# Hybrid block: forget-gated attention, gated causal convolution, output projection and MLP

A Trainium2 kernel in raw Bass, and a series of changes to it. Each change is traced through the code, then its result is given.

SP streams each weight chunk into a four-slot ring `raw`; ScalarE rounds it into the two-slot `w_hi` and the Vector engine puts the remainder into `w_lo`. PE multiplies these with high and low parts of the activations, three products per 128-row tile, accumulates in PSUM, and counts finished chunks on `s_mm`. One loop computes the gated inputs of the convolution, a second runs the head pairs with attention interleaved between projection chunks and convolution taps, and later loops do the output projections and the MLP. GpSimd builds the constants and passes the decay rows through DRAM. Every hand-over between engines is ordered by a counting semaphore, and a chunk's index gives the counts that `s_raw`, `s_hi`, `s_lo` and `s_mm` are awaited at.

## The inputs

The reference program's inputs, by name, type and shape:

~~~text
x: float32 [1, 512, 1024]
meta_tokens: float32 [16, 1024]
norm_mix_gain: float32 [1, 1024]
w_in: float32 [1, 1024, 7184]
b_forget: float32 [1, 16]
w_attn_out: float32 [1, 1024, 1024]
b_glu: float32 [1, 2048]
conv_dw_w: float32 [1, 31, 1024]
conv_dw_b: float32 [1, 1024]
conv_ln_gain: float32 [1, 1024]
conv_ln_bias: float32 [1, 1024]
w_conv_out: float32 [1, 1024, 1024]
b_conv_out: float32 [1, 1024]
w_out: float32 [1, 1024, 1024]
norm_mlp_gain: float32 [1, 1024]
w_mlp_up: float32 [1, 1024, 4096]
w_mlp_down: float32 [1, 4096, 1024]
final_norm_gain: float32 [1024]
~~~

## The kernel

This version passes the check below. Parts that the changes do not touch are left out, as marked.

~~~python
from contextlib import ExitStack
import concourse.bass as bass
from concourse import mybir
F32 = mybir.dt.float32
F32R = mybir.dt.float32r
ALU = mybir.AluOpType
ACT = mybir.ActivationFunctionType
AX_X = mybir.AxisListType.X
P = 128
D = 1024
KT = D // P
NT = 512
META = 16
T = NT + META
H = 16
HD = 64
PAIRS = H // 2
QT = NT // P
TAPS = 31
HALF = T // 2
FF = 4 * D
BLOCKS = FF // D
RMS_EPS = 1e-6
LN_EPS = 1e-5
MASKED = -1.0e30
O_Q, O_K, O_V, O_F = 0, D, 2 * D, 3 * D
O_GLU = O_F + H
O_GA = O_GLU + 2 * D
O_GC = O_GA + D
PAD = TAPS - 1 - META
UW = PAD + T
TAPS_EARLY = 7
TAPS_LATE = TAPS - TAPS_EARLY
RAW = 4
SPLIT = 2
N_F = 0
N_GLU = 1
N_PAIR = N_GLU + 2 * KT
N_GC = N_PAIR + 4 * PAIRS
N_AO = N_GC + KT
N_CO = N_AO + KT
N_WO = N_CO + KT
N_MLP = N_WO + KT
N_ALL = N_MLP + 2 * KT * BLOCKS
R_BGV = TAPS
R_BGS = TAPS + 1
R_CB = TAPS + 2
R_LG = TAPS + 3
R_LB = TAPS + 4
R_CO = TAPS + 5
R_G2 = TAPS + 6
NR = TAPS + 7
def build(nc, x, meta_tokens, norm_mix_gain, w_in, b_forget, w_attn_out, b_glu, conv_dw_w, conv_dw_b,
          conv_ln_gain, conv_ln_bias, w_conv_out, b_conv_out, w_out, norm_mlp_gain, w_mlp_up,
          w_mlp_down, final_norm_gain, out):
    ds = bass.ds
    with ExitStack() as ctx:
        def sb(name, shape, dt=F32):
            return ctx.enter_context(nc.sbuf_tensor(name, shape, dt))
        def sem(name):
            return ctx.enter_context(nc.semaphore(name))
# ... lines 62 to 94 left out
        with ExitStack() as pairs_only:
            k_a, k_b, q_a, q_b = (pairs_only.enter_context(nc.sbuf_tensor(name, [P, 2, 2, width], F32R))
# ... lines 97 to 100 left out
        decay_dram = nc.dram_tensor("decay_dram", (2, H * T), F32R, kind="Internal").ap()
        pj = ctx.enter_context(nc.psum_tensor("pj", [P, 2, 1024], F32))
        pS = ctx.enter_context(nc.psum_tensor("pS", [P, 1024], F32))
        pTO = ctx.enter_context(nc.psum_tensor("pTO", [P, 1024], F32))
# ... lines 105 to 121 left out
        def count(k, it=None, per=0):
            return k if it is None else it * per + k
        def wait(eng, signal, k, it=None, per=0):
            if it is None and k <= 0:
                return
            assert k > 0
            eng.wait_ge(signal, count(k, it, per))
        def par(row, m):
            return prm[:, ds(m * NR + row, 1)]
        def feat(buf, m):
            return buf[:, ds(m * NT, NT)]
        def feat_in(buf, m):
            return buf[:, ds(m * T, NT)]
        def conv_gate(m):
            return u[:, ds(m * UW, NT)]
        AT = 512 - HALF
        def prod(c, width=NT):
            return pj[:, c % 2, AT:AT + T] if width == T else pj[:, c % 2, 0:NT]
        def y_psum(t):
            return (pS[:, :], pTO[:, :], pj[:, 0, :], pj[:, 1, :])[t]
        def in_cols(buf, t):
            view = buf[:, :].rearrange("p (m t) -> p m t", t=T)
            return view[:, :, 0:META] if t == QT else view[:, :, META + t * P:META + (t + 1) * P]
        def in_psum(t):
            if t == QT:
                return pS[:, 0:KT * META].rearrange("p (m t) -> p m t", t=META)
            return y_psum(t).rearrange("p (m t) -> p m t", t=P)
        def scores(q):
            nk = META + P * (q + 1)
            at = (0, 512, 0, AT)[q]
            return pS[:, at:at + nk]
# ... lines 153 to 165 left out
        s_g1 = sem("s_g1")
        s_again = sem("s_again")
        s_x = [sem(f"s_x{t}") for t in range(QT + 1)]
        s_par = sem("s_par")
        s_bf = sem("s_bf")
        s_const = sem("s_const")
        s_constr = sem("s_constr")
        s_one = sem("s_one")
        s_pT = sem("s_pT")
        s_prm = sem("s_prm")
        s_ss = sem("s_ss")
        s_sd = sem("s_sd")
        s_rstd = sem("s_rstd")
        s_xs = sem("s_xs")
        s_xT = sem("s_xT")
        s_inhi = sem("s_inhi")
        s_inlo = sem("s_inlo")
        s_rT = sem("s_rT")
        s_res = sem("s_res")
# ... lines 185 to 243 left out
        def _(sp):
            def load(src, c, it=None, per=4):
                if it is not None or c >= RAW:
                    wait(sp, s_hi, c - RAW + 1, it, per)
                    wait(sp, s_lo, c - RAW + 1, it, per)
                sp.dma_start(raw[:, c % RAW, :].rearrange("p (k n) -> p k n", n=P), src).then_inc(s_raw[c % RAW], 16)
            def columns(w, col, rows=None):
                src = w[0][:, ds(col, P)] if rows is None else w[0][rows, ds(col, P)]
                return src.rearrange("(k p) n -> p k n", p=P)
            for t in range(QT):
                sp.dma_start(x_tok[:, t, :], x[0, t * P:(t + 1) * P, :]).then_inc(s_x[t], 16)
            load(columns(w_in, O_F), N_F)
            for c in range(3):
                load(columns(w_in, O_GLU + (1 - c % 2) * D + c // 2 * P), N_GLU + c)
            load(columns(w_in, O_GLU + P), N_GLU + 3)
            with sp.Fori(0, KT // 2 - 1) as it:
                for c in range(4):
                    load(columns(w_in, it * (2 * P) + (O_GLU + (1 - c % 2) * D + (c // 2 + 2) * P)),
                         N_GLU + 4 + c, it)
            with sp.Fori(1, PAIRS + 1) as i:
                for c, o in enumerate((O_V, O_Q, O_K, O_GA)):
                    load(columns(w_in, i * P + (o - P)), N_PAIR - 4 + c, i)
            with sp.Fori(0, KT // 4) as it:
                for j in range(4):
                    load(columns(w_in, it * (4 * P) + (O_GC + j * P)), N_GC + j, it)
            for first, w in ((N_AO, w_attn_out), (N_CO, w_conv_out), (N_WO, w_out)):
                if w is w_out:
                    sp.wait_ge(s_clo, KT)
                    sp.dma_start(x_again, x[0].rearrange("(t p) d -> p t d", p=P)).then_inc(s_again, 16)
                with sp.Fori(0, KT // 4) as it:
                    for j in range(4):
                        load(columns(w, it * (4 * P) + j * P), first + j, it)
            with sp.Fori(0, BLOCKS) as b:
                for j in range(KT):
                    load(columns(w_mlp_up, b * D + j * P), N_MLP + j, b, 2 * KT)
                for j in range(KT):
                    load(columns(w_mlp_down, j * P, ds(b * D, D)), N_MLP + KT + j, b, 2 * KT)
            sp.wait_ge(s_mix, KT)
            sp.dma_start(gain_bc, final_norm_gain.partition_broadcast(P)).then_inc(s_gain, 16)
            for t in range(QT):
                sp.wait_ge(s_y4, t + 1)
                sp.dma_start(out[0, t * P:(t + 1) * P, :], y_tok[:, t, :]).then_inc(s_out, 16)
            sp.wait_ge(s_out, 16 * QT)
        @block.gpsimd
        def _(pool):
            nc.gpsimd.memset(ident[:, :], 0.0).then_inc(s_const, 1)
            nc.gpsimd.memset(mask[:, :], 0.0).then_inc(s_const, 1)
            nc.gpsimd.memset(ones[:, :], 1.0).then_inc(s_const, 1)
            nc.gpsimd.memset(mean_w[:, :], 1.0 / D).then_inc(s_const, 1)
            nc.gpsimd.memset(eps_rms[:, :], RMS_EPS).then_inc(s_const, 1)
            nc.gpsimd.memset(eps_ln[:, :], LN_EPS).then_inc(s_const, 1)
            pool.wait_ge(s_const, 6)
            nc.gpsimd.affine_select(out=ident[:, :], in_=ident[:, :], compare_op=ALU.not_equal, fill=1.0,
                                    base=0, pattern=[[-1, P]], channel_multiplier=1).then_inc(s_const, 1)
            nc.gpsimd.affine_select(out=mask[:, :], in_=mask[:, :], compare_op=ALU.is_ge, fill=MASKED,
                                    base=0, pattern=[[-1, P]], channel_multiplier=1).then_inc(s_const, 1)
            pool.wait_ge(s_f, 9)
            for part in range(2):
                pool.dma_start(decay_dram[part, :].rearrange("(h t) -> h t", t=T),
                               dec_rows[:, part, :]).then_inc(s_decw, 16)
            pool.wait_ge(s_decw, 32)
            def rows(pair, slot):
                pool.dma_start(k_b[HD:HD + 2, slot, :, :].rearrange("p h t -> p (h t)"),
                               decay_dram[:, ds(pair * (2 * T), 2 * T)]).then_inc(s_dec[slot], 16)
            rows(0, 0)
            rows(1, 1)
            with pool.Fori(0, PAIRS // 2 - 1) as it:
                for slot in range(2):
                    pool.wait_ge(s_S, it * 16 + 8 * (slot + 1))
                    rows(it * 2 + (slot + 2), slot)
        @block.scalar
        def _(act):
            A = nc.scalar.activation
            def high(c, it=None, per=4):
                wait(act, s_raw[c % RAW], 16 * (c // RAW + 1), it, 16 * per // RAW)
                wait(act, s_mm, c - SPLIT + 1, it, per)
                A(w_hi[:, c % SPLIT, :], raw[:, c % RAW, :], ACT.Copy).then_inc(s_hi, 1)
            act.dma_start(x_meta, meta_tokens[:, :]).then_inc(s_x[QT], 16)
            act.dma_start(gain_in, norm_mix_gain[0].partition_broadcast(P)).then_inc(s_g1, 16)
            for r0, rows, src in ((0, TAPS, conv_dw_w[0]), (R_BGV, 2, b_glu[0].rearrange("(a d) -> a d", d=D)),
                                  (R_CB, 1, conv_dw_b), (R_LG, 1, conv_ln_gain), (R_LB, 1, conv_ln_bias),
                                  (R_CO, 1, b_conv_out), (R_G2, 1, norm_mlp_gain)):
                act.dma_start(prow[r0:r0 + rows, :], src).then_inc(s_par, 16)
            act.dma_start(bf[:, :], b_forget.rearrange("a h -> h a")).then_inc(s_bf, 16)
            act.wait_ge(s_const, 6)
            def token_root(i, t):
                n = P if t < QT else META
                src = x_tok[:, t, :] if t < QT else x_meta
                act.wait_ge(s_x[t], 16)
                wait(act, s_ss, i)
                A(junk[0:n, 0:D], src, ACT.Square, accum_out=ss[0:n, t:t + 1]).then_inc(s_ss, 1)
                act.wait_ge(s_ss, i + 1)
                A(sd[0:n, t:t + 1], ss[0:n, t:t + 1], ACT.Sqrt, bias=eps_rms[0:n, :], scale=1.0 / D).then_inc(s_sd, 1)
            def in_high(i, t):
                act.wait_ge(s_xT, i + 1)
                A(in_cols(in_hi, t), in_psum(t), ACT.Copy).then_inc(s_inhi, 1)
            token_root(0, QT)
            for i in range(QT):
# ... lines 342 to 344 left out
            high(0)
            in_high(2, 2)
            in_high(3, QT)
            in_high(4, 3)
            high(1)
            act.wait_ge(s_const, 8)
            A(ident_r[:, :], ident[:, :], ACT.Copy).then_inc(s_constr, 1)
            A(mask_r[:, :], mask[:, :], ACT.Copy).then_inc(s_constr, 1)
            act.wait_ge(s_pT, 1)
            A(prm[:, :], pS[:, 512:512 + KT * NR], ACT.Copy).then_inc(s_prm, 1)
            act.wait_ge(s_prm, 1)
            act.wait_ge(s_f, 2)
            A(f_e, f_e, ACT.Abs).then_inc(s_f, 1)
            act.wait_ge(s_f, 3)
            A(f_e, f_e, ACT.Exp, scale=-1.0).then_inc(s_f, 1)
            act.wait_ge(s_f, 4)
            A(f_e, f_e, ACT.Ln, bias=ones[0:H, 0:1]).then_inc(s_f, 1)
            with act.Fori(0, KT // 2) as it:
                for j in range(2):
                    m = it * 2 + j
                    high(N_GLU + 2 * j + 1, it)
                    act.wait_ge(s_mm, it * 4 + (N_GLU + 2 * j + 1))
                    act.wait_ge(s_u, it * 2 + (j + 1))
                    A(vT[:, :], prod(N_GLU + 2 * j, T), ACT.Sigmoid, bias=par(R_BGS, m)).then_inc(s_sig, 1)
                    high(N_GLU + 2 * j + 2, it)
            act.wait_ge(s_f, 7)
            A(dec_rows[:, 0, :], f_m, ACT.Copy).then_inc(s_f, 1)
            def softmax(s, k, it=None):
                U = 8 * k + s
                wait(act, s_max, U + 1, it, 16)
                wait(act, s_T, U - 1, it, 16)
                nk = META + P * (s % QT + 1)
                A(prob[:, s % 2, 0:nk], scores(s % QT), ACT.Exp, bias=nmax[:, s:s + 1],
                  accum_out=rsum[:, s:s + 1]).then_inc(s_exp, 1)
            def probs_real(s, k, it=None):
                U = 8 * k + s
                wait(act, s_T, U + 1, it, 16)
                wait(act, s_pv, U - 1, it, 16)
                nr = P * (s % QT + 1)
                A(pT_meta[:, s % 2, :], pO7[0:META, 0:P], ACT.Copy).then_inc(s_pm, 1)
                A(pT[:, s % 2, 0:nr], pT6[:, 0:nr], ACT.Copy).then_inc(s_pr, 1)
            def out_high(k, it=None):
                wait(act, s_oT, k + 1, it, 2)
                A(feat(mid_hi, count(k, it, 2)), pT6, ACT.Copy).then_inc(s_ohi, 1)
            def pair_step(s, k, it=None):
                c = N_PAIR + 4 * k + s // 2
                if s % 2 == 0 and c > N_PAIR:
                    wait(act, s_mm, c, it, 8)
                if s == 0 and k > 0:
                    A(feat(ga, count(k - 1, it, 2)), prod(c - 1), ACT.Copy).then_inc(s_gev, 1)
                if s == 2:
                    wait(act, s_vT, 2 * k, it, 4)
                    A(vT[:, :], prod(c - 1, T), ACT.Copy).then_inc(s_vev, 1)
                if s in (4, 6):
                    dst, width, scale, done = (q_a, NT, HD ** -0.5, s_qh) if s == 4 else (k_a, T, 1.0, s_kh)
                    for h in range(2):
                        A(dst[0:HD, k % 2, h, :], prod(c - 1, width)[h * HD:(h + 1) * HD, :], ACT.Copy,
                          scale=scale).then_inc(done, 1)
                attention_step(s, k, it)
                if s == 4:
                    wait(act, s_qh, 2 * k + 2, it, 4)
                    A(q_b[0:HD, k % 2, :, :], q_a[0:HD, k % 2, :, :].bitcast(F32), ACT.Copy).then_inc(s_dup, 1)
                if s == 6:
                    wait(act, s_kh, 2 * k + 2, it, 4)
                    A(k_a[HD:P, k % 2, :, :], k_a[0:HD, k % 2, :, :].bitcast(F32), ACT.Copy).then_inc(s_dup, 1)
                if s % 2 == 0:
                    high(c + 1, it, 8)
                if s == 4:
                    wait(act, s_vT, 2 * k + 1, it, 4)
                    A(v_real[:, k % 2, :], pT6, ACT.Copy).then_inc(s_v, 1)
                if s == 5:
                    wait(act, s_vT, 2 * k + 2, it, 4)
                    A(v_meta[:, k % 2, :], pT6[0:META, 0:P], ACT.Copy).then_inc(s_v, 1)
            def attention_step(s, k, it=None):
                if 1 <= k <= PAIRS:
                    softmax(s, k - 1, it)
                if s == 0 and k >= 2:
                    probs_real(7, k - 2, it)
                if s > 0 and 1 <= k <= PAIRS:
                    probs_real(s - 1, k - 1, it)
                if s == 2 and k >= 2:
                    out_high(k - 2, it)
            for k in range(2):
                for s in range(8):
                    pair_step(s, k)
            with act.Fori(0, PAIRS // 2 - 1) as it:
                for k in (2, 3):
                    for s in range(8):
                        pair_step(s, k, it)
            for k in (PAIRS, PAIRS + 1):
                for s in range(8):
                    c = N_PAIR + 4 * k + s // 2
                    if s % 2 == 0:
                        act.wait_ge(s_mm, c)
                        if c == N_GC:
                            A(feat(ga, KT - 1), prod(c - 1), ACT.Copy).then_inc(s_gev, 1)
                        else:
                            act.wait_ge(s_conv, KT * TAPS)
                            A(conv_gate(c - 1 - N_GC), prod(c - 1), ACT.Copy).then_inc(
                                s_gev if c < N_AO - 1 else s_ev, 1)
                    attention_step(s, k)
                    if s % 2 == 0:
                        high(c + 1)
                    if k > PAIRS and s == 2:
                        act.wait_ge(s_mu, 1)
                        A(bc[:, 0, :], pS[:, 0:NT], ACT.Copy).then_inc(s_mus, 1)
                    if k > PAIRS and 3 <= s <= 6:
                        for m in (2 * s - 6, 2 * s - 5):
# ... lines 453 to 455 left out
            act.wait_ge(s_var, KT)
            A(bc[:, 1, :], pS[:, NT:2 * NT], ACT.Sqrt, bias=eps_ln[:, :]).then_inc(s_lsd, 1)
            act.wait_ge(s_mm, N_AO)
            A(conv_gate(KT - 1), prod(N_AO - 1), ACT.Copy).then_inc(s_ev, 1)
            act.wait_ge(s_ev, 2)
            def conv_high(m):
                act.wait_ge(s_s, m + 1)
                A(feat_in(in_hi, m), feat(cv, m), ACT.Copy).then_inc(s_chi, 1)
            for m in range(KT):
                high(N_AO + m + 1)
                A(feat(ga, m), feat(ga, m), ACT.Sigmoid).then_inc(s_gas, 1)
                act.wait_ge(s_t, m + 1)
                A(pT[:, m % 2, :], feat(cv, m), ACT.Identity, bias=par(R_LB, m), scale=par(R_LG, m)).then_inc(s_y, 1)
                A(prob[:, m % 2, 0:NT], feat(cv, m), ACT.Sigmoid, bias=par(R_LB, m), scale=par(R_LG, m)).then_inc(s_y, 1)
                A(conv_gate(m), conv_gate(m), ACT.Sigmoid).then_inc(s_gcs, 1)
                if m:
# ... lines 472 to 487 left out
            def mlp(k, it=None):
                for j in range(KT):
# ... lines 490 to 496 left out
                    wait(act, s_hf, KT * k + j + 1, it, KT)
                    A(feat(mid_hi, j), prob[:, j % 2, 0:NT], ACT.Copy).then_inc(s_fhi, 1)
                for j in range(KT):
                    c = N_MLP + 2 * KT * k + KT + j
# ... lines 501 to 506 left out
            for t in range(QT):
# ... lines 508 to 510 left out
                act.wait_ge(s_yss, t + 1)
                A(sd[:, t:t + 1], ss[:, t:t + 1], ACT.Sqrt, bias=eps_rms[:, :], scale=1.0 / D).then_inc(s_ysd, 1)
        @block.vector
        def _(dve):
            V = nc.vector
            def low(c, it=None, per=4):
                wait(dve, s_hi, c + 1, it, per)
                V.tensor_tensor(w_lo[:, c % SPLIT, :], raw[:, c % RAW, :], w_hi[:, c % SPLIT, :].bitcast(F32),
                                ALU.subtract).then_inc(s_lo, 1)
            V.memset(f_one, 1.0).then_inc(s_one, 1)
            V.memset(q_b[HD:HD + 2, :, :, :].bitcast(F32), 1.0).then_inc(s_one2, 1)
            dve.wait_ge(s_g1, 16)
            def scale_tokens(i, t):
                n = P if t < QT else META
                dve.wait_ge(s_sd, i + 1)
                V.reciprocal(rstd[0:n, t:t + 1], sd[0:n, t:t + 1]).then_inc(s_rstd, 1)
                dve.wait_ge(s_rstd, i + 1)
                V.scalar_tensor_tensor(out=xs_tok[:, t, :] if t < QT else xs_meta,
                                       in0=x_tok[:, t, :] if t < QT else x_meta, scalar=rstd[0:n, t:t + 1],
                                       in1=gain_in[0:n, :], op0=ALU.mult, op1=ALU.mult).then_inc(s_xs, 1)
            def in_low(i, t):
                dve.wait_ge(s_inhi, i + 1)
                V.tensor_tensor(in_cols(in_lo, t), in_psum(t), in_cols(in_hi, t).bitcast(F32),
                                ALU.subtract).then_inc(s_inlo, 1)
            scale_tokens(0, QT)
            for i in range(QT):
                scale_tokens(i + 1, i)
                if i >= 2:
                    in_low(i - 2, i - 2)
            low(0)
            in_low(2, 2)
            in_low(3, QT)
            in_low(4, 3)
            low(1)
            dve.wait_ge(s_prm, 1)
            dve.wait_ge(s_xs, QT + 1)
            V.memset(u[:, :].rearrange("p (m t) -> p m t", t=UW)[:, :, 0:PAD], 0.0).then_inc(s_u, 1)
            dve.wait_ge(s_mm, N_F + 1)
            dve.wait_ge(s_bf, 16)
            V.tensor_scalar(f_e, prod(N_F, T)[0:H, :], bf[:, :], None, ALU.add).then_inc(s_f, 1)
            V.tensor_scalar(f_m, prod(N_F, T)[0:H, :], bf[:, :], 0.0, ALU.add, ALU.min).then_inc(s_f, 1)
            low(2)
            dve.wait_ge(s_f, 5)
            V.tensor_tensor(f_l, f_e, f_m, ALU.subtract).then_inc(s_f, 1)
# ... lines 555 to 557 left out
            def tap(j, m, done):
                dst = feat(cv, m)
                src = u[:, ds(m * UW + j, NT)]
                if j == 0:
                    V.tensor_scalar(dst, src, par(0, m), par(R_CB, m), ALU.mult, ALU.add).then_inc(s_conv, 1)
                else:
                    dve.wait_ge(s_conv, done)
                    V.scalar_tensor_tensor(out=dst, in0=src, scalar=par(j, m), in1=dst, op0=ALU.mult,
                                           op1=ALU.add).then_inc(s_conv, 1)
            with dve.Fori(0, KT // 2) as it:
                for jj in range(2):
                    m = it * 2 + jj
                    g = N_GLU + 2 * jj
                    low(g + 2, it)
                    dve.wait_ge(s_mm, it * 4 + (g + 2))
                    dve.wait_ge(s_sig, it * 2 + (jj + 1))
                    V.scalar_tensor_tensor(out=u[:, ds(m * UW + PAD, T)], in0=prod(g + 1, T), scalar=par(R_BGV, m),
                                           in1=vT[:, :], op0=ALU.add, op1=ALU.mult).then_inc(s_u, 1)
                    dve.wait_ge(s_u, it * 2 + (jj + 2))
                    for j in range(TAPS_EARLY):
                        if j == 3:
                            low(g + 3, it)
                        tap(j, m, it * (2 * TAPS_EARLY) + (jj * TAPS_EARLY + j))
            dve.wait_ge(s_f, 8)
            V.tensor_tensor(dec_rows[:, 1, :], f_m, dec_rows[:, 0, :].bitcast(F32), ALU.subtract).then_inc(s_f, 1)
            def row_max(s, k, it=None):
                U = 8 * k + s
                wait(dve, s_S, U + 1, it, 16)
                V.tensor_reduce(nmax[:, s:s + 1], scores(s % QT), AX_X, ALU.max, negate=True).then_inc(s_max, 1)
            def sum_reciprocal(s, k, it=None):
                U = 8 * k + s
                wait(dve, s_exp, U + 1, it, 16)
                V.reciprocal(rinv[:, s:s + 1], rsum[:, s:s + 1]).then_inc(s_rinv, 1)
            def head_out(s, k, it=None):
                U = 8 * k + s
                wait(dve, s_pv, U + 1, it, 16)
                wait(dve, s_rinv, U + 1, it, 16)
                at = (s % QT) * P + (s // QT) * HD
                V.tensor_scalar(o_sb[:, k % 2, at:at + HD], pO7[:, P:P + HD], rinv[:, s:s + 1], None,
                                ALU.mult).then_inc(s_o, 1)
            LATE = [len(range(s, TAPS_LATE, 8)) for s in range(8)]
            def taps(s, k, it, first, last):
                for i in range(first, last):
                    j = TAPS_EARLY + i
                    m = count(k, it, 2)
                    tap(j, m, count(KT * TAPS_EARLY + TAPS_LATE * k + i, it, 2 * TAPS_LATE))
            def attention_step(s, k, it=None):
                if 1 <= k <= PAIRS:
                    row_max(s, k - 1, it)
                if s in (4, 6) and k < PAIRS:
                    c = N_PAIR + 4 * k + s // 2 - 1
                    hi, dst, rows, width, scale, ready, done = (
                        (q_a, q_a, slice(HD, P), NT, HD ** -0.5, s_qh, s_ql) if s == 4 else
                        (k_a, k_b, slice(0, HD), T, 1.0, s_kh, s_kl))
                    for h in range(2):
                        wait(dve, ready, 2 * k + 2, it, 4)
                        V.scalar_tensor_tensor(out=dst[rows, k % 2, h, :], in0=prod(c, width)[h * HD:(h + 1) * HD, :],
                                               scalar=scale, in1=hi[0:HD, k % 2, h, :].bitcast(F32), op0=ALU.mult,
                                               op1=ALU.subtract).then_inc(done, 1)
                t0 = sum(LATE[:s])
                if k < PAIRS:
                    taps(s, k, it, t0, t0 + 1)
                before = (7, k - 2) if s == 0 else (s - 1, k - 1)
                has = k >= 2 if s == 0 else 1 <= k <= PAIRS
                if has:
                    sum_reciprocal(*before, it)
                if k < PAIRS:
                    taps(s, k, it, t0 + 1, t0 + LATE[s])
                if has:
                    head_out(*before, it)
                if s == 2 and k >= 2:
                    wait(dve, s_ohi, k - 1, it, 2)
                    V.tensor_tensor(feat(mid_lo, count(k - 2, it, 2)), pT6,
                                    feat(mid_hi, count(k - 2, it, 2)).bitcast(F32), ALU.subtract).then_inc(s_olo, 1)
            def pair_step(s, k, it=None):
                c = N_PAIR + 4 * k + s // 2
                attention_step(s, k, it)
                if s % 2 == 0 and c > N_PAIR:
                    low(c + 1, it, 8)
            for k in range(2):
                for s in range(8):
                    pair_step(s, k)
            with dve.Fori(0, PAIRS // 2 - 1) as it:
                for k in (2, 3):
                    for s in range(8):
                        pair_step(s, k, it)
            for k in (PAIRS, PAIRS + 1):
# ... lines 645 to 653 left out
            def silu(m):
                dve.wait_ge(s_y, 2 * m + 2)
                V.tensor_tensor(feat(cv, m), pT[:, m % 2, :], prob[:, m % 2, 0:NT], ALU.mult).then_inc(s_s, 1)
                dve.wait_ge(s_chi, m + 1)
                V.tensor_tensor(feat_in(in_lo, m), feat(cv, m), feat_in(in_hi, m).bitcast(F32),
                                ALU.subtract).then_inc(s_clo, 1)
            for m in range(KT):
# ... lines 661 to 663 left out
                if m:
                    silu(m - 1)
                dve.wait_ge(s_mm, c + 1)
                dve.wait_ge(s_gas, m + 1)
                V.tensor_tensor(feat(ga, m), prod(c), feat(ga, m), ALU.mult).then_inc(s_ev, 1)
            silu(KT - 1)
            with dve.Fori(0, KT // 4) as it:
                for j in range(4):
                    m = it * 4 + j
                    c = N_CO + j
                    low(c + 1, it)
                    dve.wait_ge(s_mm, it * 4 + (c + 1))
                    dve.wait_ge(s_gcs, m + 1)
                    V.scalar_tensor_tensor(out=pT[:, j % 2, :], in0=prod(c), scalar=par(R_CO, m), in1=conv_gate(m),
# ... lines 678 to 697 left out
            def mlp(k, it=None):
# ... lines 699 to 711 left out
                for j in range(KT):
# ... lines 713 to 715 left out
                    wait(dve, s_mm, c + 1, it, 2 * KT)
                    V.tensor_tensor(feat(res, j), prod(c), feat(res, j), ALU.add).then_inc(s_acc, 1)
            mlp(0)
            with dve.Fori(0, BLOCKS - 2) as it:
# ... lines 720 to 722 left out
            for t in range(QT):
                dve.wait_ge(s_ysd, t + 1)
                V.reciprocal(rstd[:, t:t + 1], sd[:, t:t + 1]).then_inc(s_yr, 1)
                dve.wait_ge(s_yr, t + 1)
                V.scalar_tensor_tensor(out=y_tok[:, t, :], in0=y_psum(t), scalar=rstd[:, t:t + 1], in1=gain_bc,
                                       op0=ALU.mult, op1=ALU.mult).then_inc(s_y4, 1)
        @block.tensor
        def _(pe):
            mm = nc.tensor.matmul
            def chunk(c, part, parts, rhs_hi, rhs_lo, width=NT, first=None):
                stride = T if rhs_hi is in_hi else NT
                full = width == T
                base = META if c < N_AO and not full else 0
                total = 3 * KT
                for i in range(total * part // parts, total * (part + 1) // parts):
                    kt, what = divmod(i, 3)
                    if first is not None and what == 0:
                        first(kt)
                    wt = (w_hi, w_hi, w_lo)[what][:, c % SPLIT, kt * P:(kt + 1) * P]
                    src = (rhs_hi, rhs_lo, rhs_hi)[what]
                    flags = dict(start=i == 0, stop=i == total - 1)
                    if full:
                        for h in range(2):
                            last = mm(prod(c, T)[:, h * HALF:(h + 1) * HALF], wt,
                                      src[:, kt * T + h * HALF:kt * T + (h + 1) * HALF], **flags)
                    else:
                        at = kt * stride + base
                        last = mm(prod(c), wt, src[:, at:at + NT], **flags)
                if part == parts - 1:
                    last.then_inc(s_mm, 1)
            def begin(c, it=None, per=4):
                wait(pe, s_lo, c + 1, it, per)
                wait(pe, s_ev, c - N_AO + 1, it, per)
            pe.wait_ge(s_const, 8)
            for i, t in enumerate((0, 1, 2, QT, 3)):
                pe.wait_ge(s_xs, t + 2 if t < QT else 1)
                if t == QT:
                    pe.wait_ge(s_inlo, 1)
                for m in range(KT):
                    src = xs_tok[:, t, m * P:(m + 1) * P] if t < QT else xs_meta[:, m * P:(m + 1) * P]
                    n = P if t < QT else META
                    last = nc.tensor.transpose(in_psum(t)[:, m, :], src, ident[0:n, 0:n])
                last.then_inc(s_xT, 1)
            pe.wait_ge(s_par, 16 * 7)
            for m in range(KT):
                last = nc.tensor.transpose(pS[:, 512 + m * NR:512 + (m + 1) * NR], prow[:, m * P:(m + 1) * P],
                                           ident[0:NR, 0:NR])
            last.then_inc(s_pT, 1)
            pe.wait_ge(s_lo, 1)
            pe.wait_ge(s_inlo, QT + 1)
            chunk(0, 0, 1, in_hi, in_lo, T)
            with pe.Fori(0, KT // 2) as it:
                for j in range(2):
                    g = N_GLU + 2 * j
                    pe.wait_ge(s_lo, it * 4 + (g + 1))
                    if j == 1:
                        pe.wait_ge(s_sig, it * 2 + 1)
                    else:
                        pe.wait_ge(s_u, it * 2 + 1)
                    chunk(g, 0, 1, in_hi, in_lo, T)
                    pe.wait_ge(s_lo, it * 4 + (g + 2))
                    pe.wait_ge(s_u, it * 2 + (j + 1))
                    pe.wait_ge(s_f, 2)
                    chunk(g + 1, 0, 1, in_hi, in_lo, T)
            def unit_scores(s, k, it=None):
                U = 8 * k + s
                h, q = divmod(s, QT)
                if s == 0:
# ... lines 791 to 798 left out
                for a, b in (((0, nk),) if q < 3 else ((0, HALF), (HALF, nk))):
# ... lines 800 to 803 left out
                    if diagonal:
                        last = mm(dst[:, nk - P:nk], ident_r[:, :], mask_r[:, :], start=False, stop=True)
                last.then_inc(s_S, 1)
            def unit_transpose(s, k, it=None):
                U = 8 * k + s
                wait(pe, s_exp, U + 1, it, 16)
                wait(pe, s_o, U, it, 16)
                wait(pe, s_pr, U, it, 16)
                nc.tensor.transpose(pO7[:, 0:P], prob[:, s % 2, 0:P], ident[:, :])
                for t in range(s % QT + 1):
                    last = nc.tensor.transpose(pT6[:, t * P:(t + 1) * P],
                                               prob[:, s % 2, META + t * P:META + (t + 1) * P], ident[:, :])
                last.then_inc(s_T, 1)
            def unit_out(s, k, it=None):
                U = 8 * k + s
# ... lines 819 to 825 left out
                for t in range(q + 1):
                    last = mm(dst, pT[:, s % 2, t * P:(t + 1) * P],
                              v_real[:, k % 2, t * P + h * HD:t * P + (h + 1) * HD], start=False, stop=t == q)
                last.then_inc(s_pv, 1)
            def pair_step(s, k, it=None):
                c = N_PAIR + 4 * k + s // 2
                width = T if k < PAIRS and s // 2 in (0, 2) else NT
                part = 3 * (s % 2)
                if s % 2 == 0:
                    wait(pe, s_lo, c + 1, it, 8)
                    if k < PAIRS:
                        signal, n, per = ((s_kl, 2 * k, 4), (s_gev, k, 2), (s_vev, k + 1, 2), (s_ql, 2 * k + 2, 4))[s // 2]
                    elif c == N_GC:
                        signal, n, per = s_kl, 2 * PAIRS, 0
                    else:
                        signal, n, per = s_gev, c - N_GC + PAIRS - 1, 0
                    wait(pe, signal, n, it, per)
                chunk(c, part, 6, in_hi, in_lo, width)
                has = k >= 2 if s == 0 else 1 <= k <= PAIRS
                before = (7, k - 2) if s == 0 else (s - 1, k - 1)
                if 1 <= k <= PAIRS:
                    unit_scores(s, k - 1, it)
                chunk(c, part + 1, 6, in_hi, in_lo, width)
                if has:
                    if s == 3 and k >= 2:
                        wait(pe, s_olo, k - 1, it, 2)
                    if k < PAIRS and s in (5, 6):
                        wait(pe, s_v, 2 * k + s - 4, it, 4)
                    unit_transpose(*before, it)
                chunk(c, part + 2, 6, in_hi, in_lo, width)
                if has:
                    unit_out(*before, it)
                if s == 2 and k >= 2:
                    pair_out(k - 2, it)
                if k < PAIRS and s == 4:
                    wait(pe, s_vev, k + 1, it, 2)
                    for t in range(QT):
                        last = nc.tensor.transpose(pT6[:, t * P:(t + 1) * P], vT[:, META + t * P:META + (t + 1) * P],
                                                   ident[:, :])
                    last.then_inc(s_vT, 1)
                if k < PAIRS and s == 5:
                    wait(pe, s_v, 2 * k + 1, it, 4)
                    nc.tensor.transpose(pT6[:, 0:P], vT[:, 0:P], ident[:, :]).then_inc(s_vT, 1)
            def pair_out(k, it=None):
                wait(pe, s_o, 8 * k + 8, it, 16)
                for q in range(QT):
                    last = nc.tensor.transpose(pT6[:, q * P:(q + 1) * P], o_sb[:, k % 2, q * P:(q + 1) * P], ident[:, :])
                last.then_inc(s_oT, 1)
            pe.wait_ge(s_sig, KT)
            pe.wait_ge(s_u, KT + 1)
            pe.wait_ge(s_constr, 2)
            pe.wait_ge(s_one2, 1)
            for k in range(2):
                for s in range(8):
                    pair_step(s, k)
            with pe.Fori(0, PAIRS // 2 - 1) as it:
                for k in (2, 3):
                    for s in range(8):
# ... lines 884 to 886 left out
            for s in range(8):
                pair_step(s, PAIRS + 1)
                if s == 1:
                    pe.wait_ge(s_conv, KT * TAPS)
                    pe.wait_ge(s_exp, 8 * PAIRS)
                    for m in range(KT):
                        last = mm(pS[:, 0:NT], mean_w[:, :], cv[:, m * NT:(m + 1) * NT], start=m == 0, stop=m == KT - 1)
                    last.then_inc(s_mu, 1)
                if 3 <= s <= 6:
                    for m in (2 * s - 6, 2 * s - 5):
# ... lines 897 to 899 left out
            for n0, hi, lo, ready in ((N_AO, mid_hi, mid_lo, s_olo), (N_CO, in_hi, in_lo, s_clo)):
                with pe.Fori(0, KT // 4) as it:
                    for j in range(4):
                        begin(n0 + j, it)
                        chunk(n0 + j, 0, 1, hi, lo,
                              first=(lambda kt: pe.wait_ge(ready, kt + 1)) if j == 0 else None)
            for m in range(KT):
                c = N_WO + m
                begin(c)
                wait(pe, s_again, 16 if m == 0 else 0)
                for t in range(QT):
                    last = nc.tensor.transpose((pT6 if m % 2 == 0 else pO7)[:, t * P:(t + 1) * P],
                                               x_again[:, t, m * P:(m + 1) * P], ident[:, :])
                last.then_inc(s_rT, 1)
                chunk(c, 0, 1, mid_hi, mid_lo, first=(lambda kt: pe.wait_ge(s_mlo, kt + 1)) if m == 0 else None)
            def mlp_begin(c, k, j, it, up):
                wait(pe, s_lo, c + 1, it, 2 * KT)
                if k == 0 and up and j < 2:
                    pe.wait_ge(s_ev, c - N_AO + 1)
                elif up and j < 2:
                    wait(pe, s_acc, KT * k - 1 + j, it, KT)
                elif up:
                    wait(pe, s_relu, KT * k + j - 1, it, KT)
                elif j < 2:
                    wait(pe, s_relu, KT * (k + 1) - 1 + j, it, KT)
                else:
                    wait(pe, s_acc, KT * k + j - 1, it, KT)
# ... lines 927 to 951 left out
_INS = ["x", "meta_tokens", "norm_mix_gain", "w_in", "b_forget", "w_attn_out", "b_glu", "conv_dw_w", "conv_dw_b",
        "conv_ln_gain", "conv_ln_bias", "w_conv_out", "b_conv_out", "w_out", "norm_mlp_gain", "w_mlp_up",
        "w_mlp_down", "final_norm_gain"]
_OUTS = [((1, NT, D), "float32")]
def kernel(**inputs):
# ... lines 957 to 962 left out
    for name in _INS:
        a = _np.ascontiguousarray(inputs[name])
        arrays[f"in_{name}_dram"] = a
        args.append(nc.dram_tensor(f"in_{name}_dram", a.shape, _mybir.dt.from_np(a.dtype), kind="ExternalInput").ap())
    for i, (shape, dtype) in enumerate(_OUTS):
        dt = _mybir.dt.from_np(_np.dtype(dtype))
        args.append(nc.dram_tensor(f"out_{i}_dram", shape, dt, kind="ExternalOutput").ap())
# ... lines 970 to 974 left out
~~~

## The check

Each version is built for the chip and then run in the instruction-level simulator with its race detector on. The run must end, and the outputs must be finite and agree with the reference within bounds. A version can fail by a data race (a PSUM bank conflict among them), a semaphore race, a deadlock, NaN or inf, wrong values, a read of memory that it has not written, or a refusal by the build. The simulator fills memory that was never written with NaN and refuses most reads of bytes that still belong to an earlier tile.

## Change 1, to the kernel above

~~~diff
--- before.py
+++ after.py
@@ -42,14 +42,15 @@
 N_WO = N_CO + KT
 N_MLP = N_WO + KT
 N_ALL = N_MLP + 2 * KT * BLOCKS
-R_BGV = TAPS
-R_BGS = TAPS + 1
-R_CB = TAPS + 2
-R_LG = TAPS + 3
-R_LB = TAPS + 4
-R_CO = TAPS + 5
-R_G2 = TAPS + 6
-NR = TAPS + 7
+R_G1 = TAPS
+R_BGV = TAPS + 1
+R_BGS = TAPS + 2
+R_CB = TAPS + 3
+R_LG = TAPS + 4
+R_LB = TAPS + 5
+R_CO = TAPS + 6
+R_G2 = TAPS + 7
+NR = TAPS + 8
 def build(nc, x, meta_tokens, norm_mix_gain, w_in, b_forget, w_attn_out, b_glu, conv_dw_w, conv_dw_b,
           conv_ln_gain, conv_ln_bias, w_conv_out, b_conv_out, w_out, norm_mlp_gain, w_mlp_up,
           w_mlp_down, final_norm_gain, out):
~~~

The change adds a parameter row index R_G1 at TAPS, moves the later row indices up by one and raises NR to TAPS + 8. Two things are to be checked: whether every row of `prow` that the transposes into `pS` read has been written by a DMA, and whether the `KT * NR` columns starting at column 512 of `pS` stay inside their bank.

The seven `act.dma_start(prow[r0:r0 + rows, :], src)` transfers write 31 tap rows from row 0, two rows at `R_BGV` and one row each at `R_CB`, `R_LG`, `R_LB`, `R_CO` and `R_G2`. With the new indices these are rows 0 to 30 and 32 to 38: 38 rows, while `NR` is 39. No printed line writes row `R_G1` = 31. PE awaits all seven transfers with `pe.wait_ge(s_par, 16 * 7)`, but each transpose reads `prow[:, m * P:(m + 1) * P]` with all its rows, row 31 included.

`pS` has 1024 fp32 columns, two banks of 512. The span is `KT * NR` = 312 columns, 512 to 823, so it stays inside the second bank.

The unwritten row becomes column 31 of each of the eight blocks in `pS`. `A(prm[:, :], pS[:, 512:512 + KT * NR], ACT.Copy)` then reads the whole span. No printed `par` call names `R_G1`, yet the copy itself already reads the NaN that stands for never-written memory.

Verdict: it produces NaN or inf.

Result: the version produced NaN or inf.

~~~text
NonfiniteError: pS has 1024 nan elements, 2.564102564102564%
~~~

## Change 2, to the kernel above

~~~diff
--- before.py
+++ after.py
@@ -297,20 +297,25 @@
                                     base=0, pattern=[[-1, P]], channel_multiplier=1).then_inc(s_const, 1)
             nc.gpsimd.affine_select(out=mask[:, :], in_=mask[:, :], compare_op=ALU.is_ge, fill=MASKED,
                                     base=0, pattern=[[-1, P]], channel_multiplier=1).then_inc(s_const, 1)
+            for r0, rows, src in ((0, TAPS, conv_dw_w[0]), (R_BGV, 2, b_glu[0].rearrange("(a d) -> a d", d=D)),
+                                  (R_CB, 1, conv_dw_b), (R_LG, 1, conv_ln_gain), (R_LB, 1, conv_ln_bias),
+                                  (R_CO, 1, b_conv_out), (R_G2, 1, norm_mlp_gain)):
+                pool.dma_start(prow[r0:r0 + rows, :], src).then_inc(s_par, 16)
+            pool.dma_start(bf[:, :], b_forget.rearrange("a h -> h a")).then_inc(s_bf, 16)
             pool.wait_ge(s_f, 9)
             for part in range(2):
                 pool.dma_start(decay_dram[part, :].rearrange("(h t) -> h t", t=T),
                                dec_rows[:, part, :]).then_inc(s_decw, 16)
             pool.wait_ge(s_decw, 32)
-            def rows(pair, slot):
+            def rows_back(pair, slot):
                 pool.dma_start(k_b[HD:HD + 2, slot, :, :].rearrange("p h t -> p (h t)"),
                                decay_dram[:, ds(pair * (2 * T), 2 * T)]).then_inc(s_dec[slot], 16)
-            rows(0, 0)
-            rows(1, 1)
+            rows_back(0, 0)
+            rows_back(1, 1)
             with pool.Fori(0, PAIRS // 2 - 1) as it:
                 for slot in range(2):
                     pool.wait_ge(s_S, it * 16 + 8 * (slot + 1))
-                    rows(it * 2 + (slot + 2), slot)
+                    rows_back(it * 2 + (slot + 2), slot)
         @block.scalar
         def _(act):
             A = nc.scalar.activation
@@ -319,13 +324,9 @@
                 wait(act, s_mm, c - SPLIT + 1, it, per)
                 A(w_hi[:, c % SPLIT, :], raw[:, c % RAW, :], ACT.Copy).then_inc(s_hi, 1)
             act.dma_start(x_meta, meta_tokens[:, :]).then_inc(s_x[QT], 16)
-            act.dma_start(gain_in, norm_mix_gain[0].partition_broadcast(P)).then_inc(s_g1, 16)
-            for r0, rows, src in ((0, TAPS, conv_dw_w[0]), (R_BGV, 2, b_glu[0].rearrange("(a d) -> a d", d=D)),
-                                  (R_CB, 1, conv_dw_b), (R_LG, 1, conv_ln_gain), (R_LB, 1, conv_ln_bias),
-                                  (R_CO, 1, b_conv_out), (R_G2, 1, norm_mlp_gain)):
-                act.dma_start(prow[r0:r0 + rows, :], src).then_inc(s_par, 16)
-            act.dma_start(bf[:, :], b_forget.rearrange("a h -> h a")).then_inc(s_bf, 16)
-            act.wait_ge(s_const, 6)
+            act.wait_ge(s_const, 1)
+            A(sd[:, 0:1], eps_rms[:, :], ACT.Sqrt).then_inc(s_sd, 1)
+            act.wait_ge(s_sd, 1)
             def token_root(i, t):
                 n = P if t < QT else META
                 src = x_tok[:, t, :] if t < QT else x_meta
~~~

The change moves the `prow` and `bf` loads to the GpSimd queue, drops the `gain_in` load, and puts an early Sqrt of `eps_rms` into `sd` behind a shorter `s_const` wait. Two things are to be checked: whether `s_const` at 1 guarantees that `eps_rms` has been written, and whether `s_g1` reaches the 16 that the Vector engine awaits before `scale_tokens`.

GpSimd issues six memsets, each with `.then_inc(s_const, 1)`: `ident`, `mask`, `ones`, `mean_w`, `eps_rms`, `eps_ln`. `eps_rms` is the fifth. ScalarE now has `act.wait_ge(s_const, 1)` and then `A(sd[:, 0:1], eps_rms[:, :], ACT.Sqrt)`. A count of 1 says that one memset, that of `ident`, has completed, and no other wait stands in front of the Sqrt. ScalarE reads `eps_rms` with nothing ordering it behind the memset that fills it: a data race.

The removed `gain_in` transfer was the only printed line that raises `s_g1`. `dve.wait_ge(s_g1, 16)` therefore never passes, and the Vector engine stops before `scale_tokens`: a second fault, a deadlock. A third is the extra count that the Sqrt adds to `s_sd`, which would let `dve.wait_ge(s_sd, i + 1)` pass one root early.

The race is met first. The Sqrt follows a single `dma_start` on ScalarE and needs nothing from the Vector engine, whereas a stalled queue ends the program only when the others have run out of work.

Verdict: it fails with a data race.

Result: the version failed with a data race.

~~~text
RaceCondition: Single-core race (core 0)
READ(eps_rms) without proper synchronization with prior op WRITE(eps_rms) which is Pool instruction #9, but this READ is only synchronized with Pool instructions through #5.
Prior Instruction I-511 :  PL Memset out=[dt.float32@eps_rms_set:[[1, 128], [1, 1]]] mode=Const constant=897988541  update:S[s_const]++1
Current Instruction I-569 : ACT Activation wait:S[s_const]>=1 out=[dt.float32@sd_set:[[5, 128], [1, 1]]] in=[dt.float32@eps_rms_set:[[1, 128], [1, 1]], 0, 1, 0] func=ActivationFunctionType.Sqrt  update:S[s_sd]++1
~~~

## Change 3, to the kernel above

~~~diff
--- before.py
+++ after.py
@@ -367,6 +367,7 @@
                     act.wait_ge(s_u, it * 2 + (j + 1))
                     A(vT[:, :], prod(N_GLU + 2 * j, T), ACT.Sigmoid, bias=par(R_BGS, m)).then_inc(s_sig, 1)
                     high(N_GLU + 2 * j + 2, it)
+                    high(N_GLU + 2 * j + 3, it)
             act.wait_ge(s_f, 7)
             A(dec_rows[:, 0, :], f_m, ACT.Copy).then_inc(s_f, 1)
             def softmax(s, k, it=None):
@@ -407,7 +408,7 @@
                 if s == 6:
                     wait(act, s_kh, 2 * k + 2, it, 4)
                     A(k_a[HD:P, k % 2, :, :], k_a[0:HD, k % 2, :, :].bitcast(F32), ACT.Copy).then_inc(s_dup, 1)
-                if s % 2 == 0:
+                if s % 2 == 0 and c > N_PAIR:
                     high(c + 1, it, 8)
                 if s == 4:
                     wait(act, s_vT, 2 * k + 1, it, 4)
@@ -416,8 +417,6 @@
                     wait(act, s_vT, 2 * k + 2, it, 4)
                     A(v_meta[:, k % 2, :], pT6[0:META, 0:P], ACT.Copy).then_inc(s_v, 1)
             def attention_step(s, k, it=None):
-                if 1 <= k <= PAIRS:
-                    softmax(s, k - 1, it)
                 if s == 0 and k >= 2:
                     probs_real(7, k - 2, it)
                 if s > 0 and 1 <= k <= PAIRS:
~~~

The change adds a third `high` call per GLU step on ScalarE, skips the one at `c == N_PAIR`, and removes the `softmax` call from ScalarE's `attention_step`. Two things are to be checked: whether each weight chunk is converted into `w_hi` exactly once, so that `s_hi` counts chunks, and whether `s_exp` is still incremented for every unit that waits on it.

In iteration 0, ScalarE converted chunks 2, 3, 4 and 5, one `high` each. The added `high(N_GLU + 2 * j + 3, it)` takes chunk 4 at `j` = 0, and the next call, `high(N_GLU + 2 * j + 1, it)` at `j` = 1, takes chunk 4 again. Both write `w_hi[:, 0, :]`, and both await `s_mm` at 3, which says only that chunks 0 to 2 have been multiplied. Nothing makes the second write await the first. The Trainium skill's page "ScalarE: Activation LUTs" says that back-to-back ACTIVATEs overlap, so this is a data race on `w_hi`.

The count breaks as well. Chunks 0 to 4 with the repeat bring `s_hi` to 6, the value that `low(5)` awaits, before chunk 5 is converted. Chunks 6, 8, 10, 12, 14 and 16 repeat likewise; only chunk 18 is balanced by the skipped call.

`s_exp` is raised only in `softmax`, which no printed line now calls, so PE's `unit_transpose` of unit 0 would wait for 1 forever. That deadlock lies in the pair steps, behind the whole GLU loop, so the race is met first.

Verdict: it fails with a data race.

Result: the version failed with a data race.

~~~text
RaceCondition: Single-core race (core 0)
WRITE(w_hi) without proper synchronization with prior op WRITE(w_hi) which is Activation instruction #37, but this WRITE is only synchronized with Activation instructions through #34.
Prior Instruction I-662 : ACT Activation wait:S[s_mm]>=R[Activation_tmp_659] out=[dt.float32r@w_hi_set:[[2048, 128], [1, 1024]]] in=[dt.float32@raw_set:[[4096, 128], [1, 1024]], 0, 1, 0] func=ActivationFunctionType.Copy  update:S[s_hi]++1
Current Instruction I-665 : ACT Activation wait:S[s_mm]>=R[Activation_tmp_659] out=[dt.float32r@w_hi_set:[[2048, 128], [1, 1024]]] in=[dt.float32@raw_set:[[4096, 128], [1, 1024]], 0, 1, 0] func=ActivationFunctionType.Copy  update:S[s_hi]++1
~~~

## Change 4, to the kernel above

~~~diff
--- before.py
+++ after.py
@@ -172,7 +172,6 @@
         s_constr = sem("s_constr")
         s_one = sem("s_one")
         s_pT = sem("s_pT")
-        s_prm = sem("s_prm")
         s_ss = sem("s_ss")
         s_sd = sem("s_sd")
         s_rstd = sem("s_rstd")
@@ -351,8 +350,8 @@
             A(ident_r[:, :], ident[:, :], ACT.Copy).then_inc(s_constr, 1)
             A(mask_r[:, :], mask[:, :], ACT.Copy).then_inc(s_constr, 1)
             act.wait_ge(s_pT, 1)
-            A(prm[:, :], pS[:, 512:512 + KT * NR], ACT.Copy).then_inc(s_prm, 1)
-            act.wait_ge(s_prm, 1)
+            A(prm[:, :], pS[:, 512:512 + KT * NR], ACT.Copy).then_inc(s_sig, 1)
+            act.wait_ge(s_sig, 1)
             act.wait_ge(s_f, 2)
             A(f_e, f_e, ACT.Abs).then_inc(s_f, 1)
             act.wait_ge(s_f, 3)
@@ -416,12 +415,12 @@
                     wait(act, s_vT, 2 * k + 2, it, 4)
                     A(v_meta[:, k % 2, :], pT6[0:META, 0:P], ACT.Copy).then_inc(s_v, 1)
             def attention_step(s, k, it=None):
-                if 1 <= k <= PAIRS:
-                    softmax(s, k - 1, it)
                 if s == 0 and k >= 2:
                     probs_real(7, k - 2, it)
                 if s > 0 and 1 <= k <= PAIRS:
                     probs_real(s - 1, k - 1, it)
+                if 1 <= k <= PAIRS:
+                    softmax(s, k - 1, it)
                 if s == 2 and k >= 2:
                     out_high(k - 2, it)
             for k in range(2):
@@ -542,7 +541,7 @@
             in_low(3, QT)
             in_low(4, 3)
             low(1)
-            dve.wait_ge(s_prm, 1)
+            dve.wait_ge(s_sig, 1)
             dve.wait_ge(s_xs, QT + 1)
             V.memset(u[:, :].rearrange("p (m t) -> p m t", t=UW)[:, :, 0:PAD], 0.0).then_inc(s_u, 1)
             dve.wait_ge(s_mm, N_F + 1)
@@ -595,7 +594,8 @@
                 at = (s % QT) * P + (s // QT) * HD
                 V.tensor_scalar(o_sb[:, k % 2, at:at + HD], pO7[:, P:P + HD], rinv[:, s:s + 1], None,
                                 ALU.mult).then_inc(s_o, 1)
-            LATE = [len(range(s, TAPS_LATE, 8)) for s in range(8)]
+            def late(k):
+                return [0, 0] + [TAPS_LATE // 6] * 6 if k == 0 else [TAPS_LATE // 8] * 8
             def taps(s, k, it, first, last):
                 for i in range(first, last):
                     j = TAPS_EARLY + i
@@ -614,15 +614,17 @@
                         V.scalar_tensor_tensor(out=dst[rows, k % 2, h, :], in0=prod(c, width)[h * HD:(h + 1) * HD, :],
                                                scalar=scale, in1=hi[0:HD, k % 2, h, :].bitcast(F32), op0=ALU.mult,
                                                op1=ALU.subtract).then_inc(done, 1)
-                t0 = sum(LATE[:s])
+                t0, n = sum(late(k)[:s]), late(k)[s]
+                if s % 2 == 0 and k == 0 and s > 0:
+                    low(N_PAIR + s // 2 + 1)
                 if k < PAIRS:
-                    taps(s, k, it, t0, t0 + 1)
+                    taps(s, k, it, t0, t0 + min(n, 1))
                 before = (7, k - 2) if s == 0 else (s - 1, k - 1)
                 has = k >= 2 if s == 0 else 1 <= k <= PAIRS
                 if has:
                     sum_reciprocal(*before, it)
                 if k < PAIRS:
-                    taps(s, k, it, t0 + 1, t0 + LATE[s])
+                    taps(s, k, it, t0 + min(n, 1), t0 + n)
                 if has:
                     head_out(*before, it)
                 if s == 2 and k >= 2:
@@ -632,7 +634,7 @@
             def pair_step(s, k, it=None):
                 c = N_PAIR + 4 * k + s // 2
                 attention_step(s, k, it)
-                if s % 2 == 0 and c > N_PAIR:
+                if s % 2 == 0 and k > 0:
                     low(c + 1, it, 8)
             for k in range(2):
                 for s in range(8):
@@ -775,10 +777,7 @@
                 for j in range(2):
                     g = N_GLU + 2 * j
                     pe.wait_ge(s_lo, it * 4 + (g + 1))
-                    if j == 1:
-                        pe.wait_ge(s_sig, it * 2 + 1)
-                    else:
-                        pe.wait_ge(s_u, it * 2 + 1)
+                    pe.wait_ge(s_sig, it * 2 + (j + 1))
                     chunk(g, 0, 1, in_hi, in_lo, T)
                     pe.wait_ge(s_lo, it * 4 + (g + 2))
                     pe.wait_ge(s_u, it * 2 + (j + 1))
@@ -871,7 +870,7 @@
                 for q in range(QT):
                     last = nc.tensor.transpose(pT6[:, q * P:(q + 1) * P], o_sb[:, k % 2, q * P:(q + 1) * P], ident[:, :])
                 last.then_inc(s_oT, 1)
-            pe.wait_ge(s_sig, KT)
+            pe.wait_ge(s_sig, KT + 1)
             pe.wait_ge(s_u, KT + 1)
             pe.wait_ge(s_constr, 2)
             pe.wait_ge(s_one2, 1)
~~~

The change signals the `prm` copy on `s_sig` instead of `s_prm`, puts `probs_real` before `softmax`, and reschedules the late taps and the first pair's `low` calls. Two things are to be checked: whether the `s_sig` count awaited before the Vector engine reads `vT` implies that step's Sigmoid has finished, and whether the new `probs_real` and `softmax` order leaves no circular wait.

Let m be `it * 2 + jj`. The `prm` copy brings `s_sig` to 1 and Sigmoid m brings it to m + 2. The Vector engine awaits m + 1, which covers only Sigmoid m - 1. What orders the read of `vT` is `low(g + 2, it)` in front of it: it awaits `s_hi` at 2m + 4, the completion of `high(N_GLU + 2 * j + 2, it)`, issued right behind Sigmoid m. The Trainium skill's page "PSUM — Partial Sum Buffer" calls ScalarE's queue strict FIFO, so the Sigmoid is done. PE's m + 1 covers Sigmoid m - 1, the last reader of its `pj` slot, and `KT + 1` = 9 is reached.

`probs_real` of unit U - 1 awaits that unit's transpose, which needs `softmax` of U - 1, `probs_real` of U - 2 and `head_out` of U - 2, all from the step before. PE issues the scores of U in front of that transpose. The kernel above awaited those scores in `softmax` of U, ahead of `probs_real` of U - 1, so they need neither. No circle closes.

Verdict: it passes the check.

Result: the version passed the check.

## Change 5, on top of change 4

~~~diff
--- before.py
+++ after.py
@@ -569,7 +569,7 @@
                     g = N_GLU + 2 * jj
                     low(g + 2, it)
                     dve.wait_ge(s_mm, it * 4 + (g + 2))
-                    dve.wait_ge(s_sig, it * 2 + (jj + 1))
+                    dve.wait_ge(s_sig, it * 2 + (jj + 2))
                     V.scalar_tensor_tensor(out=u[:, ds(m * UW + PAD, T)], in0=prod(g + 1, T), scalar=par(R_BGV, m),
                                            in1=vT[:, :], op0=ALU.add, op1=ALU.mult).then_inc(s_u, 1)
                     dve.wait_ge(s_u, it * 2 + (jj + 2))
@@ -634,7 +634,7 @@
             def pair_step(s, k, it=None):
                 c = N_PAIR + 4 * k + s // 2
                 attention_step(s, k, it)
-                if s % 2 == 0 and k > 0:
+                if s % 2 == 0 and c > N_PAIR:
                     low(c + 1, it, 8)
             for k in range(2):
                 for s in range(8):
~~~

The change raises the Vector engine's `s_sig` wait in the GLU loop by one and lets `pair_step` call `low` whenever `s` is even and `c > N_PAIR`. Two things are to be checked: whether the new `s_sig` count matches the Sigmoid that fills `vT` for that step, and whether `low` runs exactly once per chunk, so that `s_lo` and `w_lo` stay in step.

Let m be `it * 2 + jj`. In the version it starts from, the `prm` copy brings `s_sig` to 1 and Sigmoid m brings it to m + 2. The new wait is `it * 2 + (jj + 2)` = m + 2, exactly that Sigmoid, and the largest, 9, is reached. Sigmoid m awaits only chunk 2m + 1 and the product of step m - 1, so this place holds.

For `k` = 0, `attention_step` already calls `low(N_PAIR + s // 2 + 1)` at `s` = 2, 4 and 6: chunks 19, 20 and 21. There `c` is 18, 19 and 20, so `c > N_PAIR` is true and `low(c + 1, it, 8)` repeats the same chunks.

At `s` = 2 the first `low` of chunk 19 brings `s_lo` to 20. SP may then load chunk 23, which awaits `s_hi` and `s_lo` at 20, into `raw` slot 23 % 4 = 3, the slot of chunk 19. Four taps later the second `low` reads slot 3 behind `s_hi` at 20 only, while that load may be writing: a data race. Its increment also brings `s_lo` to 21, which PE takes for chunk 20.

Verdict: it fails with a data race.

Result: the version failed with a data race.

~~~text
RaceCondition: Single-core race (core 0)
READ(raw) without proper synchronization with prior op WRITE(raw) that updates s_raw3 to 96, but this READ only waited on s_raw3 >= 80. The prior op is SDMA packets on HWDGE queue of SP (qSPDynamicHW) engines 0,1,2,3,4,5,6,7,8,9,10,11,12,13,14,15 (#27 on engine 0).
Prior Instruction I-145 :  SP DMACopy out=[dt.float32@raw_set+3072:[[4096, 128], [128, 8], [1, 128]], R64[SP_bcreg0_lo:SP_bcreg0_hi]] in=[dt.float32@in_w_in_dram_set:R[SP_tmp_143][[7184, 128], [919552, 8], [1, 128]], R64[SP_bcreg0_lo:SP_bcreg0_hi]] queue=qSPDynamicHW mode=Copy oob_is_err=True cce_op=AluOpType.bypass single_packet=False ant_dge_precooked=True  update:S[s_raw3]+=16
[cut]
~~~
